# A change to a kernel

A Trainium2 kernel in raw Bass. Each change is traced through the code before it is run; then its result is given, and at the end why.

## The inputs

From the reference program:

~~~python
D_MODEL = 1024
BATCH = 1
SEQ = 512
DEPTH = 2
DEC_BATCH = 8
DEC_SEQ = 1
PAST_LEN = 256
PAGE_SIZE = 128
HEAD_DIM = 64
N_HEADS_A = D_MODEL // HEAD_DIM
N_HEADS_B = D_MODEL // HEAD_DIM
N_KV_B = N_HEADS_B // 4
DILATED = ((128, 1), (512, 4), (2048, 16))
N_DIL = len(DILATED)
BLOCK = 128
ROT_DIM = HEAD_DIM // 4
ROPE_THETA = 500000.0
N_GROUPS = 4
EXPERTS_PER_GROUP = 8
N_EXPERTS = N_GROUPS * EXPERTS_PER_GROUP
TOP_K = 2
D_EXPERT = D_MODEL // 4
N_A_LAYERS = DEPTH // 2
N_B_LAYERS = DEPTH - N_A_LAYERS
SB_BIAS_MIN = 2.0
SB_BIAS_MAX = 8.0
RMS_EPS = 1e-6
NEG_INF = -1e30
kernel_name = "yoco_stickbreak_dilated_hmoe_step"
~~~

The reference program's inputs, by name, type and shape:

~~~text
x_prompt: float32 [1, 512, 1024]
x_sample: float32 [8, 1, 1024]
cache_kv_a: float32 [1, 20, 128, 2, 16, 64]
cache_kv_b1: float32 [8, 128, 2, 4, 64]
cache_kv_b2: float32 [8, 256, 2, 4, 64]
cache_kv_b3: float32 [8, 256, 2, 4, 64]
page_table: int32 [8, 2]
g_attn: float32 [2, 1024]
g_ffn: float32 [2, 1024]
w_qkv_a: float32 [1, 1024, 3072]
w_o_a: float32 [1, 1024, 1024]
sb_bias: float32 [1, 16]
g_kv: float32 [1024]
w_kv_b: float32 [1024, 1536]
k_norm_b: float32 [3, 64]
w_q_b: float32 [1, 1024, 3072]
q_norm_b: float32 [1, 3, 64]
w_o_b: float32 [1, 1024, 1024]
w_router_group: float32 [2, 1024, 4]
b_router_group: float32 [2, 4]
w_router_expert: float32 [2, 1024, 32]
b_router_expert: float32 [2, 32]
w_gate: float32 [2, 32, 1024, 256]
w_up: float32 [2, 32, 1024, 256]
w_down: float32 [2, 32, 256, 1024]
~~~

## The kernel

This version passes the check below. Parts that the changes do not touch are left out, as marked.

~~~python
import math
from contextlib import ExitStack, contextmanager
import numpy as np
import concourse.bass as bass
from concourse import mybir
F32 = mybir.dt.float32
I32 = mybir.dt.int32
ALU = mybir.AluOpType
ACT = mybir.ActivationFunctionType
AX_X = mybir.AxisListType.X
ds = bass.ds
D = 1024
SEQ, DEC = 512, 8
TOK = SEQ + DEC
HALF = TOK // 2
TILES = [(t, 128) for t in range(SEQ // 128)] + [(SEQ // 128, DEC)]
NT = len(TILES)
KT = D // 128
HD = 64
NH = D // HD
NPAIR = NH // 2
# ... lines 22 to 27 left out
NDIL = 3
# ... lines 29 to 31 left out
CAP = 64
# ... lines 33 to 36 left out
CONST = {}
# ... lines 38 to 46 left out
def constants():
    c = np.zeros((128, NCONST), np.float32)
    def put(name, a):
        lo, hi = CONST[name]
# ... lines 51 to 91 left out
class Steps:
    def __init__(self, sem):
        self.sem, self.total, self.n, self.base = sem, 0, 0, 0
# ... lines 95 to 102 left out
    def done(self):
# ... lines 104 to 109 left out
def flat(ap):
    return ap.rearrange("p a b -> p (a b)")
def lay_out(given):
# ... lines 113 to 120 left out
    weights = np.concatenate([given.pop("w_router_group"), given.pop("w_router_expert")], axis=-1)
# ... lines 122 to 124 left out
def build(nc, a, outs):
# ... lines 126 to 134 left out
    with ExitStack() as ctx:
        def sb(name, shape, dt=F32, to=ctx):
            return to.enter_context(nc.sbuf_tensor(name, shape, dt))
        live, ended = [[]], []
        def sem(name):
            live[-1].append(nc.alloc_semaphore(name=name))
            return live[-1][-1]
# ... lines 142 to 147 left out
        def clear_ended():
            while ended:
                nc.clear_and_free_semaphores(ended.pop())
        ps = ctx.enter_context(nc.psum_tensor("ps", [128, 8 * 512], F32))
        def bank(b, n=1):
            return ps[:, 512 * b:512 * (b + n)]
# ... lines 154 to 158 left out
        ident, ones = C("ident"), C("ones")
# ... lines 160 to 173 left out
        def router_of_layer(layer):
            s_r.append(sem(f"router_in{layer}"))
            s_wr.append(sem(f"router_scaled{layer}"))
            s_ahead.append(sem(f"x_turned_ahead{layer}"))
# ... lines 178 to 193 left out
        class Norm:
# ... lines 195 to 201 left out
            def load(self, sp):
                for row, g in zip(self.gb, self.gains):
                    sp.dma_start(row[:, :], g.partition_broadcast(128)).then_inc(self.s_g, 16)
# ... lines 205 to 220 left out
        class OutProjection:
# ... lines 222 to 226 left out
            def load(self, sp, turn, pairs):
                for m in pairs:
                    sp.dma_start(self.w[m], self.w_o[128 * m:128 * m + 128, :]).then_inc(self.s_in[turn], 16)
# ... lines 230 to 240 left out
            def add(self, dve, turn, i, at=6):
# ... lines 242 to 244 left out
                nc.vector.tensor_tensor(xh, xh, bank(at + n)[0:TILES[t][1], :], ALU.add).then_inc(self.s_added, 1)
            def added(self, t):
                return self.total + 2 if t == NT - 1 else self.total - 2 * (NT - 1) + 2 * t + 2
        PIECE = 2 * D
        slots = sb("slots", [128, 12 * PIECE])
        apart = sb("apart", [128, 2, PIECE])
        RING = 20
        NHOME = 12
        APART = (18, 19)
        HOME = (0, 1, 2, 3, 4, 7, 8, 5, 6, 18, 19, 9, 10, 11, 12, 13, 14, 15, 17, 16)
        SIGNALS = 8
# ... lines 256 to 266 left out
        def weights_of_layer(layer):
            s_gin.append([nc.alloc_semaphore(name=f"gate_up_in{s}_{layer}") for s in range(SIGNALS)])
            s_din.append([nc.alloc_semaphore(name=f"down_in{s}_{layer}") for s in range(SIGNALS)])
# ... lines 270 to 278 left out
        UW = HD + KQ
        WB = ARENA + KT * TOK
# ... lines 281 to 286 left out
        def unit_pieces(g):
            lo, hi = WB + g * KT * UW, WB + (g + 1) * KT * UW
# ... lines 289 to 292 left out
        def rows_of_layer(layer):
            s_back.append([nc.alloc_semaphore(name=f"y_back{t}_{layer}") for t in range(NT)])
# ... lines 295 to 306 left out
        xnT = sb("xnT_a", [128, KT, TOK], to=phA)
        EARLY_B = (ARENA + KT * TOK) // PIECE
# ... lines 309 to 312 left out
        wA = sb("wA", [128, 3, KT, 128], to=phA)
        s_w = [sem(f"w_{n}_in") for n in "qkv"]
# ... lines 315 to 318 left out
        wq_all = work[:, 0:KT * D].rearrange("p (n k c) -> p n k c", n=NPAIR, k=KT)
        gain_a = sb("gain_a", [128, KT], to=phA)
        last_norm[0] = norm
        wo_hi = sb("wo_hi", [128, NPAIR // 2, D], to=phA)
        out_a = OutProjection("a", a["w_o_a"][0], [flat(xnT)[:, D * m:D * m + D] for m in range(NPAIR // 2)]
                              + [wo_hi[:, m, :] for m in range(NPAIR // 2)], ((4, 5, 6), (0, 1, 2, 3, 7)))
        OFF = {0: 0, 1: 512, 3: 896, 2: 1024}
        QOFF = {0: 0, 2: 128, 3: 512, 1: 1024}
        DIAGONALS = ((0, 384), (896, 256))
# ... lines 328 to 333 stand in the diff
            nbias = sb("nbias", [128, NH], to=ph)
            sr = work[:, 0:4 * NZ].rearrange("p (x h n) -> p x h n", x=2, h=2)
            beta, rest = sr[:, 0], sr[:, 1]
            w = work[:, 4 * NZ:6 * NZ].rearrange("p (h n) -> p h n", h=2)
            keep = gain_row
            oh_a = wA[:, 1:3].rearrange("p q k n -> p q (k n)")
            osum, junk = oh_a[:, 0, :], flat(qkvT)[:, 0:D]
# ... lines 341 to 345 left out
            spare = wA[:, 0].rearrange("p k n -> p (k n)")
# ... lines 347 to 351 left out
            first_sems = [s_ident, s_xn, s_tp, s_ev, s_tables, s_wq]
            for first in first_sems:
                live[-1].remove(first)
            xn, idle, junk0 = vres[:, 12:14, :], vres[:, 14, 0:640], vres[:, 15, :]
            def rows_of_x(t):
# ... lines 357 to 362 stand in the diff
            s_av, s_oev, s_kvt, s_kve, s_kvo = (sem("av_done"), sem("av_copied"), sem("kv_turned"),
                                                sem("kv_tok_ready"), sem("kv_stored"))
            s_vres = sem("past_v_in")
            s_k = [sem(f"past_k_in{i}") for i in range(3)]
            s_qp, s_qr, s_qst = (sem(n) for n in ("sq_done",
# ... lines 368 to 370 left out
                sem(n) for n in ("sz_done", "sprod_done", "sz_ready", "sexp_ready", "slog_ready", "ssoftplus", "stails", "slogw",
                                 "sweights", "spv_done", "so_ready"))
# ... lines 373 to 378 stand in the diff
                lo, hi = (3 * n, 3 * n + 1) if part == 0 else (3 * n + 1, 3 * n + 3)
                return [u for u in range(lo, hi) if u < len(units)]
            @block.sync
            def _(sp):
                def load_x(t):
                    sp.dma_start(x[0:TILES[t][1], t, :], rows_of_x(t)).then_inc(s_x[t], 16)
                def load_qkv(m, n):
                    sp.dma_start(wA[:, m], a["qkv_pairs_a"][n, m]).then_inc(s_w[m], 16)
# ... lines 387 to 405 left out
                for n in range(NPAIR):
                    for m in range(3):
                        if m == 2 and n in queries:
                            if n == 0:
                                sp.wait_ge(s_qr, 1)
                                sp.dma_start(qa_rows, qrow).then_inc(s_qst, 16)
                                sp.wait_ge(s_qst, 16)
# ... lines 413 to 426 stand in the diff
                    for c in range(2):
                        dst_p = a_prompt[0, 0].rearrange("(t p) c h e -> p t c (h e)", p=128)
                        sp.dma_start(dst_p[:, :, c, 128 * n:128 * n + 128], kv_tok[:, c, 0:4, :]).then_inc(s_kvo, 16)
                        dst_s = a_sample[0, :, 0].rearrange("b c h e -> b c (h e)")
                        sp.dma_start(dst_s[:, c, 128 * n:128 * n + 128], kv_tok[0:DEC, c, 4, :]).then_inc(s_kvo, 16)
                sp.wait_ge(s_scan, 4 * NPAIR)
                norm.load(sp)
                sp.wait_ge(s_zero, 1)
                for r in range(0, 2 * TOK, 128):
                    n = min(128, 2 * TOK - r)
                    sp.dma_start(y_rows[r:r + n, :], gain_row2[0:n, :]).then_inc(s_cleared, 16)
                sp.wait_ge(s_pv, 2)
                sp.wait_ge(s_av, NPAIR)
# ... lines 440 to 442 left out
                sp.wait_ge(s_kvo, 64 * NPAIR)
            @block.tensor
            def _(pe):
                def turn_in(t):
                    rows = TILES[t][1]
                    pe.wait_ge(s_xn, t + 2)
                    if t >= 2:
                        pe.wait_ge(s_ev, t - 1)
# ... lines 451 to 481 stand in the diff
                    nc.tensor.matmul(bank(4), idle[:, 0:128], idle[:, 128:640], start=True, stop=True)
                pe.wait_ge(s_ident, 32)
                for t in range(2):
                    turn_in(t)
                project(0, 0)
                project(1, 0)
                turn_kv(0, 0)
                pe.wait_ge(s_wq, 16)
                for k in range(KT):
                    for q in range(4):
                        last = nc.tensor.matmul(bank(0)[32 * q:32 * q + DEC, 0:256].rearrange("p (n c) -> p n c", n=2), xnT[:, k, SEQ:TOK],
                                                wq_all[:, 2 * q:2 * q + 2, k, :], start=(k == 0), stop=(k == KT - 1))
                last.then_inc(s_qp, 1)
                project(2, 0)
                turn_kv(1, 0)
                def turn_weights(n, h):
                    pe.wait_ge(s_a, 2 * n + h + 1)
                    for c in (0, 1, 3, 2):
                        for b in range(c, 4):
                            o = 1536 * h + OFF[c] + 128 * (b - c)
                            last = nc.tensor.transpose(ps[:, o:o + 128], beta[:, h, QOFF[b] + 128 * c:QOFF[b] + 128 * c + 128], ident)
                    last.then_inc(s_at, 1)
                for n in range(NPAIR):
# ... lines 505 to 510 stand in the diff
                            r = slice(64 * h, 64 * h + 64)
                            o = 1536 * h + QOFF[b]
                            last = nc.tensor.matmul(ps[:, o:o + 128 * b + 128], qkvT[r, 0, 128 * b:128 * b + 128],
                                                    qkvT[r, 1, 0:128 * b + 128], start=True, stop=True)
# ... lines 515 to 528 stand in the diff
                            out_a.product(pe, 0, i)
                        turn_weights(n, 0)
                        out_a.product(pe, 0, 5)
                        out_a.product(pe, 0, 6)
                        turn_weights(n, 1)
                        out_a.product(pe, 0, 7)
                        pe.wait_ge(s_so, 1)
                        pe.wait_ge(out_a.s_added, 8)
                        tails = bank(7)
                        nc.tensor.matmul(tails[:, 0:128], C("tri"), sps[:, 0:128], start=True, stop=False, skip_group_check=True)
                        nc.tensor.matmul(tails[:, 0:128], ones, sps[:, 128:256], start=False, stop=True, skip_group_check=True)
                        nc.tensor.matmul(tails[:, 128:256], C("tri"), sps[:, 128:256], start=True, stop=True,
                                         skip_group_check=True).then_inc(s_ct, 1)
                    pe.wait_ge(s_aev, 2 * n + 2)
                    for c in range(4):
                        for x2 in range(2):
                            lo, hi = max(128 * c, 256 * x2), 256 * x2 + 256
# ... lines 546 to 567 left out
                pe.wait_ge(s_oev, 2 * NPAIR)
# ... lines 569 to 579 left out
                out_a.product(pe, 1, 3)
                pe.wait_ge(s_fin, 1)
                for m in range(NPAIR):
                    for q in range(4):
                        last = nc.tensor.matmul(bank(0)[32 * q:32 * q + DEC, 0:256], oT[:, m, SEQ:TOK],
                                                out_a.w[m][:, 256 * q:256 * q + 256], start=(m == 0), stop=(m == NPAIR - 1))
                last.then_inc(s_op, 1)
                out_a.product(pe, 1, 4)
                out_a.product(pe, 1, 5)
                out_a.product(pe, 1, 6)
                out_a.product(pe, 1, 7)
                pe.wait_ge(s_od, 2)
                pe.wait_ge(s_oa, 2)
                for t in range(2):
                    pe.wait_ge(out_a.s_added, out_a.added(t))
                    turn_tile(t).then_inc(s_ahead[0], 1)
            @block.scalar
# ... lines 597 to 603 stand in the diff
                for t in range(NT):
                    act.wait_ge(s_x[t], 16)
                    first_norm.square(act, t, junk0)
                for m in range(3):
                    for h in range(2):
# ... lines 609 to 614 stand in the diff
                        z = ps[:, 1536 * h:1536 * h + NZ]
# ... lines 616 to 625 stand in the diff
                        nc.scalar.activation(ws[:, :], ws[:, :], ACT.Ln, bias=1.0).then_inc(s_lg, 1)
                    act.wait_ge(s_at, 2 * n + 1)
                    nc.scalar.activation(w[:, 0, :], ps[:, 0:NZ], ACT.Copy).then_inc(s_aev, 1)
                    if n < LAST:
                        for h in range(2):
                            proj_copy(2, n + 1, h)
# ... lines 632 to 635 left out
                for q in range(2):
                    act.wait_ge(s_pv, q + 1)
                    nc.scalar.activation(oh_a[:, q, 512:D], bank(3 * q + 1), ACT.Copy).then_inc(s_oha, 1)
                def square(t):
                    act.wait_ge(out_a.s_added, out_a.added(t))
# ... lines 641 to 643 left out
                for q in range(2, 4):
                    nc.scalar.activation(osum[0:DEC, 256 * q:256 * q + 256], bank(0)[32 * q:32 * q + DEC, 0:256], ACT.Copy).then_inc(s_oa, 1)
# ... lines 646 to 649 left out
            def _(dve):
# ... lines 651 to 680 left out
                nc.vector.tensor_scalar(nbias[:, :], bias[:, :], -1.0, None, ALU.mult).then_inc(s_nb, 1)
                dve_do(nc.vector.memset(keep[:, :], 0.0))
                for n, at in enumerate((0, 384, 896)):
                    ins = nc.vector.tensor_scalar(keep[:, at:at + 128], C("below"), -1.0, 1.0, ALU.mult, ALU.add)
                dve_do(ins)
                def kv_copy(n, c):
                    if n:
                        dve.wait_ge(s_kvo, 64 * n)
                    dve.wait_ge(s_kvt, 2 * n + c + 1)
                    nc.vector.tensor_copy(flat(kv_tok[:, c, 0:4, :]), bank(6)).then_inc(s_kve, 1)
                    nc.vector.tensor_copy(kv_tok[0:DEC, c, 4, :], bank(7)[0:DEC, 0:128]).then_inc(s_kve, 1)
                def past_scores(u):
                    b, c = units[u]
                    dve.wait_ge(s_k[u % 3], 16 * (u // 3 + 1))
                    dve.wait_ge(s_qin[b % QSLOTS], 16 * (b // QSLOTS + 1))
                    if u:
                        dve.wait_ge(s_z, u)
# ... lines 698 to 703 stand in the diff
                    ins = nc.vector.tensor_copy(qrow[:, 256 * q:256 * q + 256], bank(0)[32 * q:32 * q + DEC, 0:256])
                ins.then_inc(s_qr, 1)
                kv_copy(0, 1)
                for n in range(NPAIR):
                    if n == LAST:
# ... lines 709 to 716 left out
                                                       op1=ALU.min).then_inc(s_zz, 1)
                    for u in units_in(n, 0):
                        past_scores(u)
# ... lines 720 to 739 stand in the diff
                                                       op1=ALU.add).then_inc(s_so, 1)
                        out_a.add(dve, 0, 7)
                    dve.wait_ge(s_at, 2 * n + 2)
                    nc.vector.tensor_copy(w[:, 1, :], ps[:, 1536:1536 + NZ]).then_inc(s_aev, 1)
                    if n == LAST:
                        dve.wait_ge(s_ct, 1)
                        nc.vector.tensor_tensor(ws[:, :], zw, bank(7)[:, 0:256], ALU.subtract).then_inc(s_lw, 1)
                    for u in units_in(n, 1):
                        past_scores(u)
                    if n == LAST - 1:
# ... lines 750 to 753 left out
                    for x2 in range(2):
                        nc.vector.tensor_copy(oT[:, n, 256 * x2:256 * x2 + 256],
                                              ps[:, 1280 + 1536 * x2:1536 + 1536 * x2]).then_inc(s_oev, 1)
# ... lines 757 to 764 left out
                nc.vector.tensor_copy(oT[:, :, SEQ:TOK], bank(2)[:, 0:DEC * NPAIR].rearrange("p (n b) -> p n b", b=DEC)).then_inc(s_fin, 1)
# ... lines 766 to 772 left out
                for n, ready, count in ((0, s_od, 2), (1, s_oa, 2)):
                    dve.wait_ge(ready, count)
                    xh = x[0:DEC, NT - 1, 512 * n:512 * n + 512]
                    nc.vector.tensor_tensor(xh, xh, osum[0:DEC, 512 * n:512 * n + 512], ALU.add).then_inc(out_a.s_added, 1)
                dve_do.done()
            @block.gpsimd
            def _(pool):
# ... lines 780 to 790 left out
                                            ).then_inc(signal, 16)
                def next_keys(some):
                    for u in some:
# ... lines 794 to 802 stand in the diff
                        pool.wait_ge(s_sg, 4 * n + 2 * h + 2)
                        for lo, step in DIAGONALS:
# ... lines 805 to 810 stand in the diff
                            past(u, 1)
                    if n == LAST - 2:
                        pool.wait_ge(s_e, len(units))
                        for u in range(6):
                            past(u, 1)
# ... lines 816 to 822 stand in the diff
        def open_ring(sp, sems):
            for s in sems:
                sp.nop().then_inc(s, 1)
        @scoped
        def moe(layer, norm):
            L = str(layer)
# ... lines 829 to 831 left out
            early = (NHOME, EARLY_B)[layer]
            s_gate_up_in, s_down_in = s_gin[layer], s_din[layer]
            with ExitStack() as ph, nc.Block() as block:
                oT_flat = flat(oT)
                xnT = [oT_flat[:, D * w:D * w + D].rearrange("p (k m) -> p k m", k=KT) for w in range(2)]
# ... lines 837 to 848 left out
                def table(half, rows, *shape):
                    lo = taken[half]
# ... lines 851 to 855 left out
                LAST = NE // 2 - 1
# ... lines 857 to 869 left out
                at = table(0, 128, 2 * NT, CAP)
# ... lines 871 to 887 left out
                kept = sb("kept" + L, [128, 2, 2, NT], to=ph)
# ... lines 889 to 979 left out
                def _(sp):
# ... lines 981 to 991 left out
                    if layer == 0:
                        sp.wait_ge(s_cleared, 16 * (-(-2 * TOK // 128)))
# ... lines 994 to 1036 left out
                def _(pe):
# ... lines 1038 to 1078 left out
                    tables(bank(7), at, [lambda rows, c, q=q: who[0:rows, c, q].rearrange("p s i -> p (s i)") for q in range(2)],
                           NE, halves=2).then_inc(s_tab, 1)
# ... lines 1081 to 1120 left out
                    def over_tables():
# ... lines 1122 to 1124 left out
                        tables(bank(7), at, [lambda rows, c: owho[0:rows, c].rearrange("p s i -> p (s i)")], 2 * NOVER).then_inc(s_tab, 1)
# ... lines 1126 to 1140 left out
                def _(act):
                    for t, rows in TILES:
# ... lines 1143 to 1148 left out
                        nc.scalar.activation(xnT[t % 2][:, :, 0:rows], src[:, :, 0:rows], ACT.Copy).then_inc(s_ev, 1)
# ... lines 1150 to 1184 left out
                    nc.scalar.activation(sel_turned[:, 0:SEQ], bank(2), ACT.Copy).then_inc(s_selt, 1)
                    nc.scalar.activation(sel_turned[:, SEQ:TOK], bank(3)[:, 0:DEC], ACT.Copy).then_inc(s_selt, 1)
                    experts(NE // 2 - 1, ROUNDS - 1, 1, last_pair=True)
                    with further_blocks(act) as (m, _):
                        act.wait_ge(s_xt, m + NE + 1)
                        nc.scalar.activation(over_xT[:, :, 0:CAP], bank(2).rearrange("p (k c) -> p k c", k=KT),
                                             ACT.Copy).then_inc(s_xe[0], 1)
# ... lines 1192 to 1197 left out
                def _(dve):
# ... lines 1199 to 1240 left out
                    V.tensor_tensor(g4[:, 2], lg[:, :, 0:NG], st[:, 0, :].unsqueeze(2).to_broadcast([128, NT, NG]),
                                    ALU.subtract).then_inc(s_ex, 1)
                    V.tensor_tensor(st[:, 6, :], st[:, 4, :], st[:, 2, :], ALU.subtract).then_inc(s_ex, 1)
# ... lines 1244 to 1327 left out
                    def experts(v, b, stored=None):
# ... lines 1329 to 1336 left out
                        for q in range(2):
                            dve.wait_ge(s_dn[q], v + 1)
                            copy_y_right(y_last if v is LAST else ysb[b], q).then_inc(s_ye[q], 1)
# ... lines 1340 to 1364 left out
                def _(pool):
# ... lines 1366 to 1368 left out
                    def gather(v):
                        if v >= 2:
                            pool.wait_ge(s_xt, 2 * (v - 1))
                        pool.indirect_dma_start(out=xs[v % 2][:, :], out_offset=None, in_=xn_rows, in_offset=rows_of(idx, 0, v),
                                                bounds_check=TOK - 1, oob_is_err=False).then_inc(s_xs[v % 2], 16)
                    def scatter(v):
                        for q in range(2):
                            pool.wait_ge(s_ye[q], 2 * v + 3)
                        pool.indirect_dma_start(out=y_rows, out_offset=rows_of(idx, 1, v), in_=ysb[v % 2][:, :], in_offset=None,
                                                bounds_check=2 * TOK - 1, oob_is_err=False).then_inc(s_yo[v % 2], 16)
# ... lines 1379 to 1387 left out
                    pool.wait_ge(s_cleared, 16 * (-(-2 * TOK // 128)))
# ... lines 1389 to 1405 left out
                    with further_blocks(pool, over_rows_free, count) as (m, _):
# ... lines 1407 to 1410 left out
                        pool.indirect_dma_start(out=xs[0][0:CAP, :], out_offset=None, in_=xn_rows,
                                                in_offset=bass.IndirectOffsetOnAxis(ap=oidx[:, 0:1], axis=0),
                                                bounds_check=TOK - 1, oob_is_err=False).then_inc(s_xs[0], 16)
# ... lines 1414 to 1416 left out
                        pool.indirect_dma_start(out=y_rows, out_offset=bass.IndirectOffsetOnAxis(ap=oidx[:, 1:2], axis=0),
                                                in_=ysb[0][0:CAP, :], in_offset=None,
                                                bounds_check=2 * TOK - 1, oob_is_err=False).then_inc(o_yo, 16)
# ... lines 1420 to 1425 left out
            with ExitStack() as ph, nc.Block() as block:
# ... lines 1427 to 1464 left out
                def _(act):
                    for k in range(2):
                        nc.scalar.activation(weigh[:, k, :], ident[0:DEC, 0:DEC], ACT.Copy, scale=wts[0:DEC, k, FEW:FEW + 1]).then_inc(s_act, 1)
                    for t in SHARED:
                        act.wait_ge(s_back[layer][t], 32)
                        nc.scalar.activation(far(t), far(t), ACT.Copy, scale=wts[:, 1, t:t + 1]).then_inc(s_act, 1)
                    act.wait_ge(s_sum, NT)
                    for q in range(4):
                        nc.scalar.activation(x[0:DEC, FEW, 256 * q:256 * q + 256], bank(0)[32 * q:32 * q + DEC, 0:256], ACT.Copy).then_inc(s_act, 1)
# ... lines 1474 to 1509 left out
        def layer_b(norm, next_norm):
# ... lines 1511 to 1523 left out
            with ExitStack() as ph, nc.Block() as block:
# ... lines 1525 to 1556 left out
                s_kvo = [sem(f"b_kv_stored{g}") for g in range(NDIL)]
                s_cb, s_xt, s_xc, s_gn, s_gain, s_rso, s_rsi, s_ws, s_proj, s_ev, s_rope, s_kk = (
# ... lines 1559 to 1575 left out
                def _(sp):
                    def next_weights(j, g):
                        sp.wait_ge(s_proj, NCHUNK * (3 * (j - 1) + g) + NT)
                        load_unit(sp, j, g)
                    def store_kv(j, g):
                        sp.wait_ge(s_rope, 3 * j + g + 1)
                        out_p, out_s, rows = kv_out[g]
                        for which, src in ((1, vo[:, j % 2, g]), (0, tok[:, g, 0:4, HD:2 * HD])):
                            dst = out_p[0, :, which, j, :]
                            if g:
                                sp.dma_start(dst.rearrange("(i r) e -> i r e", r=4), src).then_inc(s_kvo[g], 16)
                            else:
                                sp.dma_start(dst, src[:, 3, :]).then_inc(s_kvo[g], 16)
                        for which, c in ((1, 0), (0, HD)):
                            sp.dma_start(out_s[:, 0, which, j, :], tok[0:DEC, g, 4, c:c + HD]).then_inc(s_kvo[g], 16)
                        sp.dma_start(q_rows[g, :, j, :], tok[0:DEC, g, 4, 2 * HD:]).then_inc(s_kvo[g], 16)
# ... lines 1592 to 1625 left out
                    for j in range(NKV):
# ... lines 1627 to 1631 left out
                        else:
                            sp.wait_ge(s_proj, NCHUNK * NDIL * NKV)
# ... lines 1634 to 1639 left out
                        for g in range(2):
                            if j < NKV - 2:
                                next_weights(j + 2, g)
                            elif j == NKV - 2:
                                sp.wait_ge(s_proj, NCHUNK * (3 * (NKV - 1) + g) + NT)
# ... lines 1645 to 1649 left out
                def _(pe):
# ... lines 1651 to 1656 left out
                    def project(j, g, c, between=None):
                        n = 3 * j + g
                        i = NCHUNK * n + c
                        if c == 0:
                            pe.wait_ge(s_ws, 2 * n + 2)
                        if i >= 2:
                            pe.wait_ge(s_ev, i - 1)
                        if c < 4:
                            cols = slice(128 * c, 128 * c + 128) if g == 0 else slice(c, SEQ, 4)
                            if n == 0:
                                pe.wait_ge(s_xc, c + 1)
                            for kt in range(KT):
                                if kt == KT // 2 and between:
                                    between()
                                last = nc.tensor.matmul(bank(i % 2)[:, 0:UW], xT[:, kt, cols], wB[:, g, kt, :],
                                                        start=(kt == 0), stop=(kt == KT - 1))
                        else:
                            if n == 0:
                                pe.wait_ge(s_xc, NT)
                            for kt in range(KT):
                                for q in range(4):
                                    last = nc.tensor.matmul(bank(i % 2)[32 * q:32 * q + DEC, 0:UQ], xT[:, kt, SEQ:TOK],
                                                            wB[:, g, kt, UQ * q:UQ * q + UQ], start=(kt == 0), stop=(kt == KT - 1))
                        last.then_inc(s_proj, 1)
# ... lines 1681 to 1738 left out
                    def weigh(j, i):
# ... lines 1740 to 1745 left out
                        for n, (g, b, lo, o) in enumerate(blocks):
                            cols = slice(b, SEQ, 4) if g else slice(128 * b, 128 * b + 128)
                            v = vo[:, j % 2, g, b if g or lo else b - 1, :]
                            for h in range(2):
                                last = nc.tensor.matmul(bank(2)[64 * h:64 * h + 64, cols], v, pT[:, q % 2, 512 * h + 128 * o:512 * h + 128 * o + 128],
                                                        start=(s == 0 and n == 0), stop=(s == 3 and n == len(blocks) - 1),
                                                        skip_group_check=True)
# ... lines 1753 to 1853 left out
                def _(act):
# ... lines 1855 to 1883 left out
                    def p_copy(j, i):
# ... lines 1885 to 1888 left out
                        lo = 128 if i % 4 == 2 else 0
# ... lines 1890 to 1899 left out
                def _(dve):
# ... lines 1901 to 1980 left out
                    def p_copy(j, i):
# ... lines 1982 to 1985 left out
                        lo = 128 if i % 4 == 2 else 0
# ... lines 1987 to 2144 left out
            with ExitStack() as ph, nc.Block() as block:
# ... lines 2146 to 2178 left out
                def _(pe):
# ... lines 2180 to 2208 left out
                    for q in range(2):
                        for g, lo, hi in ((0, 0, 128),) + tuple((g, 128 + lo, 128 + hi) for g, lo, hi in ranges):
                            for m in range(2):
                                for i in range(4):
                                    last = nc.tensor.matmul(scores_of(q)[32 * i:32 * i + 32, lo:hi], qm[:, m, DEC * g + 4 * q + i, :],
                                                            keysT[:, 4 * q + i, m, lo:hi], start=(m == 0), stop=(m == 1),
                                                            skip_group_check=True)
# ... lines 2216 to 2370 left out
~~~

## The check

Each version is built for the chip and then run in the instruction-level simulator with its race detector on. The run must end, and the outputs must be finite and agree with the reference within bounds. A version can fail by a data race, a semaphore race, a deadlock, NaN or inf, wrong values, a read of memory that it has not written, or a refusal by the build. The simulator fills memory that was never written with NaN and refuses most reads of bytes that still belong to an earlier tile.

## Change 1, to the kernel above

~~~diff
--- before.py
+++ after.py
@@ -328,6 +328,15 @@
         SCANS = ((0, 1024, 0), (1024, 256, 256))
         NZ = 1280
         LAST = NPAIR - 1
+        HK = KT // 2
+        NPROD, NREAD = 7, 5
+        mixed = flat(wo_hi)
+        mix_w = mixed[:, 0:4 * HK * 128].rearrange("p (i k c) -> p i k c", i=4, k=HK)
+        first_p, sum_16, sum_167 = [mixed[:, 4 * HK * 128 + HALF * i:4 * HK * 128 + HALF * (i + 1)] for i in range(3)]
+        mix_x = [flat(apart)[:, HK * HALF * i:HK * HALF * (i + 1)].rearrange("p (k m) -> p k m", k=HK) for i in range(3)]
+        mix_x.append(mixed[:, D * NPAIR // 2 - HK * HALF:].rearrange("p (k m) -> p k m", k=HK))
+        def in_plain(m, n, h):
+            return 2 * m + h + 1 if n == 0 else 6 + 2 * (n - 1) + h + 1
         with ExitStack() as ph, nc.Block() as block:
             qkvT = sb("qkvT", [128, 3, TOK], to=ph)
             kv_tok = sb("kv_tok", [128, 2, NT, 128], to=ph)
@@ -357,6 +366,8 @@
                 return a["x_prompt"][0, 128 * t:128 * t + 128, :] if t < 4 else a["x_sample"][:, 0, :]
             def turned_bank(t):
                 return bank(2 * (t % 2), 2).rearrange("p (k m) -> p k m", k=KT)
+            s_mixx, s_mixw, s_mp, s_ma, s_md = (sem(n) for n in ("tokens_mixed", "weights_mixed", "mixed_products_done",
+                                                                 "mixed_read_act", "mixed_read_dve"))
             s_proj, s_pev, s_qk, s_sg = sem("proj_done"), sem("proj_copied"), sem("scores_done"), sem("sigmoids_ready")
             s_keep, s_nb, s_msk = sem("keep_ready"), sem("bias_negated"), sem("sigmoids_masked")
             s_scan, s_a, s_at, s_aev = sem("rests_scanned"), sem("weights_ready"), sem("weights_turned"), sem("weights_copied")
@@ -373,6 +384,9 @@
             s_ohd, s_oha, s_ot, s_op, s_od, s_oa = (
                 sem(n) for n in ("sheads_copied_dve", "sheads_copied_act", "sheads_turned", "srows_done", "srows_copied_dve",
                                  "srows_copied_act"))
+            early_sems = [s_mixx, s_mixw, s_mp, s_ma, s_md, s_qp, s_qr, s_qst, s_nb]
+            for early in early_sems:
+                live[-1].remove(early)
             s_w0, s_zero, s_tops = sem("sweights_cleared"), sem("zero_row"), sem("tables_read")
             units = [(b, c) for b in range(DEC) for c in range(NCH)]
             def units_in(n, part):
@@ -413,14 +427,19 @@
                             for b in queries[n]:
                                 query(b)
                         if n < LAST:
-                            sp.wait_ge(s_proj, 6 * n + 2 * m + 2)
+                            if n and m < 2:
+                                sp.wait_ge(s_mixw, 4 * n)
+                                sp.wait_ge(s_mp, NPROD * (n - 1) + (3, 6)[m])
+                            else:
+                                sp.wait_ge(s_proj, in_plain(m, n, 1))
                             load_qkv(m, n + 1)
                     if n == LAST:
-                        sp.wait_ge(s_proj, 6 * NPAIR)
-                        out_a.load(sp, 1, range(NPAIR // 2))
-                    if n == 1:
+                        sp.wait_ge(s_mp, NPROD * LAST)
+                        sp.wait_ge(s_md, NREAD * LAST)
                         out_a.load(sp, 0, (4, 5, 6))
                         out_a.load(sp, 1, (7,))
+                        sp.wait_ge(s_proj, in_plain(2, LAST, 1))
+                        out_a.load(sp, 1, range(NPAIR // 2))
                     elif n == 2:
                         load_router(sp, 0)
                     sp.wait_ge(s_kve, 4 * n + 4)
@@ -451,31 +470,62 @@
                     for k in range(KT):
                         last = nc.tensor.transpose(turned_bank(t)[:, k, 0:rows], xn[0:rows, t % 2, k:D:KT], ident[0:rows, 0:rows])
                     last.then_inc(s_tp, 1)
-                def project(m, n):
+                def project(m, n, halves=(0, 1)):
                     pe.wait_ge(s_w[m], 16 * n + 16)
-                    if m == 0 and n:
-                        pe.wait_ge(s_kve, 4 * n)
                     if m == 2:
                         pe.wait_ge(s_kve, 4 * n + 2)
                     half = SEQ // 2 if m == 0 else HALF
-                    for h in range(2):
+                    for h in halves:
+                        if n and h == 1:
+                            pe.wait_ge(s_md, NREAD * n)
                         if m == 0 and n == 0 and h == 1:
                             for t in range(2, NT):
                                 turn_in(t)
                         if n == 0:
                             pe.wait_ge(s_ev, (2, 4)[h] if m == 0 else (3, NT)[h])
                         if m == 1:
-                            pe.wait_ge(s_pev, 6 * n + h + 1)
+                            pe.wait_ge(s_pev, h + 1)
                         for k in range(KT):
                             last = nc.tensor.matmul(bank(6 + h)[:, 0:half], wA[:, m, k, :],
                                                     xnT[:, k, half * h:half * h + half],
                                                     start=(k == 0), stop=(k == KT - 1))
                         last.then_inc(s_proj, 1)
+                def mixed_part(at, weights, tokens, start, stop):
+                    for k in range(HK):
+                        last = nc.tensor.matmul(bank(at)[:, 0:HALF], weights[:, k, :], tokens[:, k, :],
+                                                start=(start and k == 0), stop=(stop and k == HK - 1), skip_group_check=True)
+                    last.then_inc(s_mp, 1)
+                def project_mixed(n):
+                    q, kw = wA[:, 0], wA[:, 1]
+                    x11, x21, x22 = xnT[:, 0:HK, 0:HALF], xnT[:, HK:KT, 0:HALF], xnT[:, HK:KT, HALF:TOK]
+                    a, d = 2 * (n - 1), NREAD * (n - 1)
+                    pe.wait_ge(s_w[0], 16 * n + 16)
+                    pe.wait_ge(s_kve, 4 * n)
+                    mixed_part(7, q[:, 0:HK], x11, True, False)
+                    pe.wait_ge(s_mixw, 4 * n)
+                    pe.wait_ge(s_mixx, 4)
+                    mixed_part(6, mix_w[:, 1], mix_x[1], True, False)
+                    pe.wait_ge(s_ma, a + 1)
+                    mixed_part(7, q[:, HK:KT], x21, False, True)
+                    pe.wait_ge(s_md, d + 1)
+                    mixed_part(6, mix_w[:, 2], mix_x[2], False, False)
+                    pe.wait_ge(s_ma, a + 2)
+                    mixed_part(7, mix_w[:, 0], mix_x[0], True, False)
+                    pe.wait_ge(s_md, d + 2)
+                    pe.wait_ge(s_w[1], 16 * n + 16)
+                    mixed_part(6, kw[:, HK:KT], mix_x[3], False, True)
+                    pe.wait_ge(s_md, d + 3)
+                    mixed_part(7, mix_w[:, 3], x22, False, True)
+                def kv_place(c, n, t):
+                    o = NZ if c == 0 and n and t == NT - 1 else 512 * 6 + 128 * t
+                    return ps[0:TILES[t][1], o:o + 128]
                 def turn_kv(c, n):
-                    pe.wait_ge(s_pev, 6 * n + 4 + 2 * c)
+                    if c == 0 and n:
+                        pe.wait_ge(s_md, NREAD * (n - 1) + 4)
+                    else:
+                        pe.wait_ge(s_pev, in_plain(1 + c, n, 1))
                     for t, rows in TILES:
-                        last = nc.tensor.transpose(ps[0:rows, 512 * 6 + 128 * t:512 * 6 + 128 * t + 128],
-                                                   qkvT[:, 1 + c, 128 * t:128 * t + rows], ident)
+                        last = nc.tensor.transpose(kv_place(c, n, t), qkvT[:, 1 + c, 128 * t:128 * t + rows], ident)
                     last.then_inc(s_kvt, 1)
                 pe.wait_ge(s_xn, 1)
                 for _ in range(5):
@@ -505,6 +555,9 @@
                     for b in (3, 2, 0, 1):
                         if n == 0 and b == 3:
                             pe.wait_ge(s_qr, 1)
+                        if b == 3 and n:
+                            pe.wait_ge(s_ma, 2 * n)
+                            pe.wait_ge(s_md, NREAD * n)
                         if b == 1 and n:
                             pe.wait_ge(s_oev, 2 * n)
                         for h in range(2):
@@ -515,14 +568,14 @@
                             if b == 1:
                                 last.then_inc(s_qk, 1)
                     if n < LAST:
-                        project(0, n + 1)
-                        project(1, n + 1)
+                        project_mixed(n + 1)
+                        turn_kv(0, n + 1)
                         turn_weights(n, 0)
-                        turn_kv(0, n + 1)
+                        project(2, n + 1, (0,))
                         turn_weights(n, 1)
-                        project(2, n + 1)
+                        project(2, n + 1, (1,))
                     else:
-                        pe.wait_ge(s_pev, 6 * NPAIR)
+                        pe.wait_ge(s_pev, in_plain(2, LAST, 1))
                         pe.wait_ge(s_kve, 4 * NPAIR)
                         pe.wait_ge(s_oev, 2 * LAST)
                         for i in range(5):
@@ -597,7 +650,7 @@
             def _(act):
                 act_do.on(act)
                 def proj_copy(m, n, h):
-                    act.wait_ge(s_proj, 6 * n + 2 * m + h + 1)
+                    act.wait_ge(s_proj, in_plain(m, n, h))
                     half = SEQ // 2 if m == 0 else HALF
                     nc.scalar.activation(qkvT[:, m, half * h:half * h + half], bank(6 + h)[:, 0:half],
                                          ACT.Copy).then_inc(s_pev, 1)
@@ -609,6 +662,19 @@
                         proj_copy(m, 0, h)
                 act.wait_ge(s_tables, 32)
                 act.wait_ge(s_nb, 1)
+                def keep_first(n):
+                    act.wait_ge(s_mp, NPROD * (n - 1) + 1)
+                    if n > 1:
+                        act.wait_ge(s_md, NREAD * (n - 1))
+                    nc.scalar.activation(first_p, bank(7)[:, 0:HALF], ACT.Copy).then_inc(s_ma, 1)
+                def first_queries(n):
+                    act.wait_ge(s_mp, NPROD * (n - 1) + 3)
+                    nc.scalar.activation(qkvT[:, 0, 0:HALF], bank(7)[:, 0:HALF], ACT.Copy).then_inc(s_ma, 1)
+                def key_copy(n):
+                    act.wait_ge(s_kvo, 64 * n)
+                    act.wait_ge(s_kvt, 2 * n + 1)
+                    nc.scalar.activation(flat(kv_tok[:, 0, 0:4, :]), bank(6), ACT.Copy).then_inc(s_kve, 1)
+                    nc.scalar.activation(kv_tok[0:DEC, 0, 4, :], ps[0:DEC, NZ:NZ + 128], ACT.Copy).then_inc(s_kve, 1)
                 for n in range(NPAIR):
                     for h in range(2):
                         act.wait_ge(s_qk, 2 * n + h + 1)
@@ -616,10 +682,10 @@
                         head = slice(2 * n + h, 2 * n + h + 1)
                         nc.scalar.activation(rest[:, h, :], z, ACT.Sigmoid, bias=nbias[:, head], scale=-SCALE).then_inc(s_sg, 1)
                         nc.scalar.activation(beta[:, h, :], z, ACT.Sigmoid, bias=bias[:, head], scale=SCALE).then_inc(s_sg, 1)
+                        if n < LAST:
+                            (keep_first, first_queries)[h](n + 1)
                     if n < LAST:
-                        for m in range(2):
-                            for h in range(2):
-                                proj_copy(m, n + 1, h)
+                        key_copy(n + 1)
                     else:
                         act.wait_ge(s_zz, 1)
                         act_do(nc.scalar.activation(ws[:, :], ws[:, :], ACT.Exp))
@@ -698,6 +764,21 @@
                     nc.vector.tensor_tensor(prod[:, :], kpast[u % 3], qb[b % QSLOTS], ALU.mult).then_inc(s_e, 1)
                     dve.wait_ge(s_e, u + 1)
                     nc.vector.reduce_sum(zs[:, c, b, :], prod[:, :].rearrange("p (h e) -> p h e", e=HD), AX_X).then_inc(s_z, 1)
+                def read(n, i, out, kept, at):
+                    dve.wait_ge(s_mp, NPROD * (n - 1) + (2, 4, 5, 6, 7)[i])
+                    if i == 0:
+                        dve.wait_ge(s_ma, 2 * n - 1)
+                        if n > 1:
+                            dve.wait_ge(s_md, NREAD * (n - 1))
+                    elif i == 2:
+                        dve.wait_ge(s_md, NREAD * (n - 1) + 2)
+                    nc.vector.tensor_tensor(out, kept, bank(at)[:, 0:HALF], ALU.add).then_inc(s_md, 1)
+                def late_keys(n):
+                    read(n, 2, qkvT[:, 1, HALF:TOK], sum_167, 7)
+                def early_keys(n):
+                    read(n, 3, qkvT[:, 1, 0:HALF], first_p, 6)
+                def late_queries(n):
+                    read(n, 4, qkvT[:, 0, HALF:TOK], sum_16, 7)
                 kv_copy(0, 0)
                 dve.wait_ge(s_qp, 1)
                 for q in range(4):
@@ -720,20 +801,27 @@
                     if n == LAST:
                         out_a.add(dve, 0, 0)
                         out_a.add(dve, 0, 1)
+                    else:
+                        read(n + 1, 0, sum_16, first_p, 6)
                     for h in range(2):
+                        if n < LAST and h == 1:
+                            early_keys(n + 1)
+                            late_queries(n + 1)
                         dve.wait_ge(s_msk, 4 * n + 2 * h + 2)
                         for lo, width, at in SCANS:
                             P = rest[:, h, lo:lo + width][:, ::-1]
                             nc.vector.tensor_tensor_scan(P, P, keep[:, at:at + width][:, ::-1], 1.0, ALU.mult, ALU.add).then_inc(s_scan, 1)
+                            if n < LAST and h == 0 and lo == 0:
+                                read(n + 1, 1, sum_167, first_p, 6)
+                        if n < LAST and h == 0:
+                            late_keys(n + 1)
                         dve.wait_ge(s_scan, 4 * n + 2 * h + 2)
                         A = beta[:, h, 0:NZ - 1]
                         nc.vector.tensor_tensor(A, A, rest[:, h, 1:NZ], ALU.mult).then_inc(s_a, 1)
                         if n == LAST:
                             out_a.add(dve, 0, 2 + 2 * h)
                             out_a.add(dve, 0, 3 + 2 * h)
-                    if n < LAST:
-                        kv_copy(n + 1, 0)
-                    else:
+                    if n == LAST:
                         out_a.add(dve, 0, 6)
                         dve.wait_ge(s_lg, 1)
                         nc.vector.scalar_tensor_tensor(out=sps[:, :], in0=zw, scalar=0.0, in1=ws[:, :], op0=ALU.max,
@@ -794,9 +882,29 @@
                         if u + 3 < len(units):
                             pool.wait_ge(s_e, u + 1)
                             past(u + 3, 0)
+                def mix_tokens():
+                    b11, b12, b21, b22 = [xnT[:, HK * i:HK * i + HK, HALF * j:HALF * j + HALF] for i in range(2) for j in range(2)]
+                    for out, one, other, after in ((0, b12, b11, 0), (2, b22, b12, 0), (1, b22, mix_x[0], 1), (3, b21, mix_x[1], 3)):
+                        if after:
+                            pool.wait_ge(s_mixx, after)
+                        nc.gpsimd.tensor_tensor(mix_x[out], one, other, ALU.subtract).then_inc(s_mixx, 1)
+                def mix_weights(n):
+                    q, kw, done = wA[:, 0], wA[:, 1], 4 * (n - 1)
+                    pool.wait_ge(s_w[0], 16 * n + 16)
+                    pool.wait_ge(s_w[1], 16 * n + 16)
+                    if n > 1:
+                        pool.wait_ge(s_mp, NPROD * (n - 1))
+                    nc.gpsimd.tensor_tensor(mix_w[:, 0], kw[:, 0:HK], kw[:, HK:KT], ALU.add).then_inc(s_mixw, 1)
+                    nc.gpsimd.tensor_tensor(mix_w[:, 2], q[:, 0:HK], kw[:, 0:HK], ALU.subtract).then_inc(s_mixw, 1)
+                    pool.wait_ge(s_mixw, done + 1)
+                    nc.gpsimd.tensor_tensor(mix_w[:, 1], mix_w[:, 0], q[:, 0:HK], ALU.subtract).then_inc(s_mixw, 1)
+                    pool.wait_ge(s_mixw, done + 3)
+                    nc.gpsimd.tensor_tensor(mix_w[:, 3], q[:, HK:KT], mix_w[:, 1], ALU.subtract).then_inc(s_mixw, 1)
                 for u in range(3):
                     past(u, 0)
                 pool.wait_ge(s_ev, NT)
+                mix_tokens()
+                mix_weights(1)
                 for n in range(NPAIR):
                     next_keys(units_in(n, 0))
                     for h in range(2):
@@ -805,6 +913,8 @@
                             d = sr[:, :, h, :].rearrange("p x (k m) -> p x k m", m=128)[:, :, lo // 128:lo // 128 + step // 128 + 1:step // 128, :]
                             nc.gpsimd.tensor_tensor(d, d, C("below").unsqueeze(1).unsqueeze(1).to_broadcast([128, 2, 2, 128]),
                                                     ALU.mult).then_inc(s_msk, 1)
+                    if n + 2 < NPAIR:
+                        mix_weights(n + 2)
                     next_keys(units_in(n, 1))
                     if 1 <= n < LAST - 1:
                         for u in (4 + 2 * n, 5 + 2 * n):
@@ -816,7 +926,7 @@
                 pool.drain()
                 for t in range(NT - 2):
                     norm.power(pool, t)
-                nc.clear_and_free_semaphores(first_sems)
+                nc.clear_and_free_semaphores(first_sems + early_sems)
                 pool_do.done()
         phA.close()
         ended.append(live.pop())
~~~

### Trace

1. The hunks in order.
- Views of `wo_hi` (4096 floats): `mix_w` 0:2048, `first_p` 2048:2308, `sum_16` 2308:2568, `sum_167` 2568:2828, `mix_x[3]` 3056:4096; `mix_x[0..2]` in `apart` 0:3120; `in_plain`.
- Five new semaphores; `early_sems` leave `live[-1]`.
- SP: new waits before `load_qkv`; `out_a.load` into `wo_hi` moves from n=1 to LAST.
- PE: `project` by halves, `project_mixed` (seven parts, banks 6 and 7), `kv_place` at `ps` 1280:1408 (bank 2).
- PE: waits before the scores; new loop order.
- ACT: `keep_first`, `first_queries`, `key_copy`; q and k `proj_copy` removed for n≥1.
- DVE: five `read`s per pair; `kv_copy(n + 1, 0)` removed.
- Pool: `mix_tokens`, `mix_weights`; `early_sems` cleared at the end.

2. Is the algebra right? HK=4, HALF=260. With A11,A12 the k-halves of q and A21,A22 those of kw: `mix_w` 0 = A21+A22 = S1, 1 = S1−A11 = S2, 2 = A11−A21 = S3, 3 = A12−S2 = S4. `mix_x` 0 = B12−B11 = T1, 1 = B22−T1 = T2, 2 = B22−B12 = T3, 3 = B21−T2.
- Bank 7: P1 = A11B11, kept in `first_p`; plus A12B21 gives C11.
- Bank 6: S2T2; `sum_16` = P1+P6; plus S3T3 gives `sum_167`; plus A22(B21−T2) with `first_p` gives P1+P6+P7−P4 = C21.
- Bank 7 restarted with S1T1: `sum_167`+P5 = C22; plus S4B22 with `sum_16` gives P1+P6+P5+P3 = C12.
This is the Winograd form, in fp32. The Trainium skill, PSUM, allows a synchronised read of a partial sum inside a group. Each DVE add has one PSUM input, and Pool touches SBUF only.

3. Counts. `s_proj` and `s_pev`: 6 at n=0, then 2 per pair; `in_plain(2,1,1)`=8, `in_plain(2,7,1)`=20 = 6+14. `in_plain` is called with m<2 only at n=0. `s_mp` reaches 49, `s_md` 35, `s_ma` 14, `s_mixw` 28 (`mix_weights(1)`, then n+2 for n=0..5). `s_kve` stays 4 per pair. `s_kvt`: n=0 gives 2, `turn_kv(0,1)` gives 3, matching `key_copy(1)`. The call of `turn_kv(1, n+1)` is left out.

4. Banks 6 and 7 inside `project_mixed(1)`.
- Part 1 (bank 7) waits `s_kve>=4`, so `kv_copy(0,1)` has left both banks.
- Part 3 waits `s_ma>=1` (`keep_first` read), part 4 `s_md>=1`, part 5 `s_ma>=2`, part 6 `s_md>=2`, part 7 `s_md>=3`.
- Readers: `s_mp` 1, 3 on ACT; 2, 4, 5, 6, 7 on DVE. ACT and DVE never hold bank 7 together: read 2 follows part 5, which follows `s_ma>=2`.
- `turn_kv(0,1)` writes bank 6 after `s_md>=4`. That count covers reads 2 and 3, which wrote the keys it transposes.
The same offsets hold at n=7: a=12, d=30.

5. `qkvT` is overwritten while scores of pair n read it? `first_queries` waits `s_mp>=3`, an increment on a matmul issued after the scores. The Trainium skill, TensorE, states that matmuls complete in program order, so the scores are done. The DVE writes wait on later `s_mp` values.

6. The new place in bank 2. The transpose for t=4 writes `ps[0:8, 1280:1408]`. ACT reads `z` = 0:1280 for h=0, which includes bank 2. The transpose follows `s_ma>=2`, raised after both h=0 sigmoids on ACT's in-order queue. The old reader of 1280:1536 is the `oT` copy of pair n−1; PE waited `s_oev>=2*n` at b=1. Next, `turn_weights(n, 0)` writes bank 2 at 1024:1280 (`OFF[2]`=1024), while `key_copy` reads 1280:1408 of the same bank, quadrant 0. Are they ordered? `turn_weights` waits only `s_a>=2n+1`, raised by DVE right after `late_keys`, which is before `early_keys` raises `s_md` to 4. So that wait is already met when `turn_kv(0, n+1)` starts, and PE goes straight from the key transposes into `turn_weights(n, 0)`. ACT, in `key_copy(n + 1)`, waits `s_kvo>=64*(n+1)` and `s_kvt>=2n+3`, then copies bank 6 and then bank 2. No `s_kve` wait stands between `turn_kv(0, n + 1)` and `turn_weights(n, 0)`. The PE write and the ACT read of bank 2 are unordered.

7. Does different columns save it? The Trainium skill, PSUM, warns that a different address in the same bank and quadrant still collides. The bank-2 transposes are the last two of ten (c=2), and ACT's bank-2 read follows a 512-column copy, so they also fall close in time. The first case is n=0: `key_copy(1)` against `turn_weights(0,0)`. The old order had `turn_weights(n,0)` before `turn_kv`, with all of `turn_kv` in banks 6 and 7.

8. Bank 6 after the key transposes. `project(2, n+1, (0,))` waits `s_kve>=4(n+1)+2`, which `key_copy` supplies; half 1 waits `s_md>=5(n+1)`, so read 4 has left bank 7. Both close. That `s_kve` wait comes after `turn_weights(n,0)`, too late for step 6.

9. Deadlock? Trip n=0: Pool finishes `mix_weights(1)` before the masks; it needs `s_w>=32`, which SP issues after `s_proj` 2 and 4. DVE's read 0 needs part 2 and `s_ma>=1`, neither needing DVE of this trip beyond `past_scores`. `late_keys` needs part 5, which needs `s_ma>=2` from ACT. `key_copy(1)` needs `s_kvo>=64`, which SP raises after `s_kve>=4`. SP at n=1 waits `s_mixw>=4`, `s_mp>=3`, 6 and loads pair 2; `mix_weights(2)` waits for those and `s_mp>=7`. SP at n=1, m=2 waits `s_proj>=8`, which PE reaches without pair-2 stores. At LAST, `s_mp>=49` and `s_md>=35` are raised in trip 6, before `out_a.product` needs `wo_hi`. No cycle shows in the printed lines.

10. SBUF reuse. `first_p` is rewritten after `s_md>=5(n−1)`; `sum_16` likewise. `mix_w` is rewritten after `s_mp>=7(n−1)`; Pool's dependent reads wait on `s_mixw` and `s_mixx`. `wA[:,0]`, `wA[:,1]` are reloaded after `s_mixw>=4n` and `s_mp` 3 and 6 of that pair, their last PE readers. Who else uses `apart` in this phase is left out.

11. The clear of `early_sems` follows Pool's `norm.power` loop, whose waits are left out; SP's waits on `s_mp` and `s_md` precede the `w_o` loads that the later products need.

12. The algebra, counts and waits on banks 6 and 7 close. The one fault in the printed lines is the unordered pair in bank 2: ACT's read in `key_copy` and PE's writes in `turn_weights(n, 0)`, present from the first trip on in every trip with n < LAST. The semaphore clear and `apart` stay unseen and come later or rank lower. The forecast is a PSUM bank conflict reported as a data race.

Verdict before the run: it fails with a data race (chance of passing: 30 in 100).

### Result

The version failed with a data race.

~~~text
PsumBankConflict: PSUM bank conflict (core 0): Activation READ(ps) and the earlier PE WRITE(ps) both use PSUM bank 2, partitions 0-31, and nothing orders them: the earlier instruction is PE instruction #186 and engine Activation is only synchronized with PE instructions through #176.
Prior Instruction I-443 :  PE Matmult out=[dt.float32@ps_set+1152:[[4096, 128], [1, 128]]] in=[dt.float32@cst_set:[[973, 128], [1, 128]], dt.float32@slots_set+17152:[[24576, 128], [1, 128]]] start_tensor_calc=True stop_tensor_calc=True is_transpose=True tile_size=(128, 128) tile_position=(0, 0)  update:S[weights_turned]++1
Current Instruction I-1499 : ACT Activation out=[dt.float32@kv_tok_set+512:[[1280, 8], [1, 128]]] in=[dt.float32@ps_set+1280:[[4096, 8], [1, 128]], 0, 1, 0] func=ActivationFunctionType.Copy  update:S[kv_tok_ready]++1
~~~

## Trying a fix

Step 6 found this fault: the "earlier" write, PE #186 at ps+1152, is the last transpose of turn_weights(0, 0), and Activation I-1499 is key_copy(1) reading ps+1280. PE must wait for both key copies before turn_weights(n, 0); the count is s_kve 4 * n + 6.

~~~diff
--- before.py
+++ after.py
@@ -571,4 +571,5 @@
                         project_mixed(n + 1)
                         turn_kv(0, n + 1)
+                        pe.wait_ge(s_kve, 4 * n + 6)
                         turn_weights(n, 0)
                         project(2, n + 1, (0,))
~~~

The second ACT copy, which reads bank 2, raises s_kve to 4n+6, so every transpose of turn_weights(n, 0) follows it. project(2, n + 1, (0,)) already waits for that count. ACT reaches key_copy before its own s_at wait, and the s_kvo it needs comes from stores of pair n, so no cycle shows. The remaining risk is a hidden second fault, such as another user of apart or a left-out wait. Chance of passing: 80 in 100.

The patched version passed the check.

The pass confirms that the missing order was the fault; the patched version was not run on a chip. The wait cures it and keeps the mixed products, but gives up the overlap of `key_copy` with the transposes of `turn_weights(n, 0)`. "PE must wait for both key copies" is too strong: only the bank-2 copy is in the reported pair, and only with the `c` = 2 transposes, before which a wait could also stand.

## Why change 1 failed

The PSUM page cited in step 7 gives the rule: two engines on one bank and quadrant must be ordered, even on different columns. Before the change the keys of the last tile, `t` = 4, went to bank 7, which `turn_weights` does not write; its next writer, `project(2, n + 1)`, waited on `s_kve` first. By the same page, a chip would raise `PSUM_COLLISION` and could read wrong keys whenever the two accesses overlap; that overlap is not run.

The trace in hindsight. Step 6 decided it, with the bank and quadrant rule of step 7. Step 8 held the remedy: it saw that `project(2, n + 1, (0,))` waits for the right `s_kve` count, but too late.

Step 7's remark that the accesses "fall close in time" was a guess about timing, and the message needs only the missing order. Steps 3, 10 and 11 touched left-out lines: the call of `turn_kv(1, n+1)`, other users of `apart`, and the waits before the clear of `early_sems`. The patched version adds only one wait, so those doubts, the algebra and the deadlock check are settled for the simulator's check only.

To carry over. When a change parks a result in spare columns of a PSUM bank, list every access to that bank and quadrant, and check that any two of them from different engines are ordered. Here a wait for the reader's count before PE's next write there gave that order.
